# A change to a kernel

A Trainium2 kernel in Tile. Each change is traced through the code before it is run; then its result is given, and at the end why.

## The inputs

From the reference program:

~~~python
D_MODEL = 1024
BATCH = 1
SEQ = 512
DEPTH = 1
CHUNK = 64
POOL_WINDOWS = (2, 4, 8, 16)
N_POOL_GROUPS = len(POOL_WINDOWS)
POOL_WIDTH = D_MODEL // 2
POOL_GROUP_DIM = POOL_WIDTH // N_POOL_GROUPS
SSM_HEAD_DIM = 64
SSM_WIDTH = 3 * D_MODEL // 2
SSM_HEADS = SSM_WIDTH // SSM_HEAD_DIM
SSM_GROUPS = 4
SSM_STATE = 128
CONV_WIDTH = 4
MIX_WIDTH = POOL_WIDTH + SSM_WIDTH
CONV_CHANNELS = SSM_WIDTH + 2 * SSM_GROUPS * SSM_STATE
IN_PROJ_WIDTH = POOL_WIDTH + SSM_WIDTH + CONV_CHANNELS + SSM_HEADS
D_FF = 2816
FFN_RES_WEIGHT = 0.5
N_SUBLAYERS = 3
NORM_EPS = 1e-5
kernel_name = "hybrid_pool_ssd_macaron_adaln_block"
_first_inputs = setup_inputs
~~~

The reference program's inputs, by name, type and shape:

~~~text
x: float32 [1, 512, 1024]
c: float32 [1, 1024]
w_ada: float32 [1, 1024, 9216]
b_ada: float32 [1, 9216]
norm_g: float32 [1, 3, 1024]
ffn1_in: float32 [1, 1024, 5632]
ffn1_out: float32 [1, 2816, 1024]
w_in: float32 [1, 1024, 4632]
w_pool: float32 [1, 4, 128, 128]
pool_scale: float32 [1, 512]
conv_w: float32 [1, 4, 2560]
conv_b: float32 [1, 2560]
dt_bias: float32 [1, 24]
a_log: float32 [1, 24]
d_skip: float32 [1, 24]
ssm_norm_g: float32 [1, 1536]
w_out: float32 [1, 2048, 1024]
ffn2_in: float32 [1, 1024, 5632]
ffn2_out: float32 [1, 2816, 1024]
final_g: float32 [1024]
~~~

## The kernel

This version passes the check below. Parts that the changes do not touch are left out, as marked.

~~~python
from contextlib import ExitStack
import numpy as np
import concourse.bass as bass
import concourse.tile as tile
from concourse import mybir
F32 = mybir.dt.float32
F32R = mybir.dt.float32r
I32 = mybir.dt.int32
AF = mybir.ActivationFunctionType
ALU = mybir.AluOpType
PSUM = bass.MemoryType.PSUM
P = 128
NT = 512
# ... lines 14 to 20 stand in the diff
EPS = 1e-5
NSTART = 3
LATE1 = 2
LATE2 = 2
# ... lines 25 to 37 stand in the diff
WARM3 = 2
BOOST = 2
SUMS_IN = 1
TURN = 7
FILL_IN = 6
SPREAD_IN = 4
LAST_KS = (10, 11, 12, 3, 2, 1, 0, 13, 14, 15)
ORDER = 'd0 B0 C0 x0 x1 x2 B1 z4 C1 x3 z5 x4 x5 B2 z6 C2 x6 z7 x7 x8 z8 z9 B3 C3 x9 z10 x10 x11 z11 p3 p2 p1 p0'
# ... lines 46 to 52 left out
FULL = (0, NT)
HALF_A, HALF_B = (0, HT), (HT, NT)
# ... lines 55 to 69 left out
K_CNT = 256
K_SEL = 282
NCONST = K_SEL + NHEAD
class Weights:
    def __init__(self, nc, pool, units, big):
        self.nc, self.pool, self.units, self.big = nc, pool, units, big
        self.raw, self.split = [], []
# ... lines 77 to 92 stand in the diff
            i = len(self.split)
# ... lines 94 to 104 stand in the diff
                    lo = self.pool.tile([P, KD * P], F32R, name="w_lo", tag="w_lo", bufs=RING)
                r = raw[:, c:c + n]
                nc.scalar.copy(out=hi[:, :n], in_=r)
                if between:
                    between()
# ... lines 110 to 115 stand in the diff
        used = max(u for u in range(len(self.units) + 1) if self.first[u] <= self.done)
# ... lines 117 to 123 stand in the diff
                self.done = self.at
            self.unit += 1
            self.ensure(self.unit + 1)
            self.fill()
        part = self.split[self.unit][self.at - self.first[self.unit]]
        self.at += 1
        return part
    def take(self, n, hold=False):
        return [self.next(hold) for _ in range(n)]
    def release(self, n, fill=True):
        self.done += n
        if fill:
            self.fill()
class Norm:
# ... lines 138 to 143 stand in the diff
        with self.blk.tc.high_priority():
            self.root = self.blk.roots(self.blk.accs[sl], sl, KD * P)
    def stats(self, sl):
        self.rs[sl] = self.blk.spread(self.root)
# ... lines 148 to 154 stand in the diff
        self.blk.nc.scalar.activation(out=xs, in_=xs, func=AF.Copy, scale=self.blk.vec[:, C_FG + k:C_FG + k + 1])
    def finish(self):
        blk, nc = self.blk, self.blk.nc
        chunks = range(HALF_B[0] // P, HALF_B[1] // P)
        n = len(chunks)
        banks = [[blk.bank() for _ in range(2)] for _ in chunks]
        todo = [(k, j) for k in range(KD) for j in range(n)]
        def turn(count):
            for k, j in todo[:count]:
                c = chunks[j]
                o = k % 4 * P
                nc.tensor.transpose(out=banks[j][k // 4][:, o:o + P], in_=blk.x[:, k, c * P:(c + 1) * P],
                                    identity=blk.ident)
            del todo[:count]
        turn(TURN)
        ps = blk.bank()
        for i, acc in enumerate(blk.accs[HALF_B]):
            blk.token_sums(ps, i * n, [acc], chunks)
        turn(len(todo))
        v, y, t, u = blk.root_tiles(n)
        count = KD * P
        V = nc.vector
        V.tensor_scalar(out=v, in0=ps[:, 0:n], scalar1=1.0 / count, scalar2=EPS, op0=ALU.mult, op1=ALU.add)
        V.scalar_tensor_tensor(out=v, in0=ps[:, n:2 * n], scalar=1.0 / count, in1=v, op0=ALU.mult, op1=ALU.add)
        blk.inv_root(v, y, t, u)
        stores = []
        for j, i in ((0, 0), (0, 1), (1, 0), (1, 1)):
            o = blk.big()
# ... lines 183 to 186 left out
            stores.append((blk.a["out1"][j * P:(j + 1) * P, i * NT:(i + 1) * NT], o))
        for dst, o in stores:
            nc.sync.dma_start(out=dst, in_=o)
    def apply(self, sl, k):
        blk = self.blk
        o = blk.x[:, k, slice(*sl)]
        blk.nc.vector.scalar_tensor_tensor(out=o, in0=o, scalar=blk.vec[:, C_FG + k:C_FG + k + 1], in1=self.rs[sl],
                                           op0=ALU.mult, op1=ALU.mult)
        blk.nc.sync.dma_start(out=blk.a["out0"][:, k, :], in_=o)
class Block:
    def __init__(self, ctx, tc, a):
        self.tc, self.nc, self.a = tc, tc.nc, a
        self.sb = ctx.enter_context(tc.tile_pool(name="sb", bufs=1))
        self.ps = ctx.enter_context(tc.tile_pool(name="ps", bufs=1, space=PSUM))
        self.W = Weights(self.nc, self.sb, self.plan(), self.big)
    def big(self, dt=F32):
        return self.sb.tile([P, NT], dt, name="big", tag="big", bufs=NBIG)
    def tmp(self, dt=F32):
        return self.sb.tile([P, NT], dt, name="tmp", tag="tmp", bufs=NTMP)
    def sq(self):
        return self.sb.tile([P, NT], F32, name="sq", tag="sq", bufs=NSQ)
    def bank(self, tag="mm"):
        return self.ps.tile([P, NT], F32, name="ps_" + tag, tag="all", bufs=8)
    def new_act(self):
        return self.big(F32R), self.big(F32R)
    def new_h(self):
        return [self.new_act() for _ in range(KD)]
    def plan(self):
        a = self.a
        u = [(a["w1s"][k], 2 * NSTART, P, False) for k in range(KD)]
        def stream(ap):
            n = ap.shape[1] // P
            for t in range(0, n, KD):
# ... lines 220 to 228 stand in the diff
        ffn(1, NSTART)
        halves(a["w_inH"])
        for kind, i in self.mixer_order():
            if kind == "in":
                u.append((a["w_in"][i], KD, P, False))
            elif kind != "dt" and i == 0:
                stream(a["w_out" + kind[3:]])
        halves(a["ffn2_inH"])
        ffn(2, 2)
        return u
    @staticmethod
    def mixer_order():
        def tile(name):
            kind, i = name[0], int(name[1:])
# ... lines 243 to 262 stand in the diff
        self.nc.scalar.copy(out=hi[:, s], in_=src[:, :n])
        eng = self.nc.gpsimd if pool else self.nc.vector
        eng.tensor_tensor(out=lo[:, s], in0=src[:, :n], in1=hi[:, s].bitcast(F32), op=ALU.subtract)
    def accumulate(self, acc, q):
        self.nc.gpsimd.tensor_tensor(out=acc, in0=acc, in1=q, op=ALU.add)
    def inv_root(self, v, y, t, u):
        V = self.nc.vector
        V.tensor_scalar(out=y.bitcast(I32), in0=v.bitcast(I32), scalar1=-0.5, scalar2=float(0x5F3759DF),
                        op0=ALU.mult, op1=ALU.add)
        V.tensor_tensor(out=t, in0=y, in1=y, op=ALU.mult)
        V.tensor_tensor(out=t, in0=t, in1=v, op=ALU.mult)
        V.tensor_scalar(out=u, in0=t, scalar1=0.375, scalar2=-1.25, op0=ALU.mult, op1=ALU.add)
        V.tensor_tensor(out=u, in0=u, in1=t, op=ALU.mult)
        V.scalar_tensor_tensor(out=y, in0=u, scalar=1.875, in1=y, op0=ALU.add, op1=ALU.mult)
        V.tensor_tensor(out=t, in0=y, in1=y, op=ALU.mult)
        V.scalar_tensor_tensor(out=t, in0=t, scalar=-0.5, in1=v, op0=ALU.mult, op1=ALU.mult)
        V.scalar_tensor_tensor(out=y, in0=t, scalar=1.5, in1=y, op0=ALU.add, op1=ALU.mult)
# ... lines 280 to 284 left out
    def root_tiles(self, n):
        return [self.sb.tile([P, NCHK], F32, name="root", tag="root", bufs=8)[:, :n] for _ in range(4)]
    def roots(self, accs, sl, count):
        chunks = range(sl[0] // P, sl[1] // P)
        ps = self.bank()
# ... lines 290 to 292 left out
        self.nc.vector.tensor_scalar(out=v, in0=ps[:, 0:n], scalar1=1.0 / count, scalar2=EPS,
                                     op0=ALU.mult, op1=ALU.add)
        self.inv_root(v, y, t, u)
        return y
    def spread(self, y):
        n = y.shape[1]
        ps = self.bank()
# ... lines 300 to 303 left out
    def square_into(self, src, sl, acc, first):
        s = slice(*sl)
        if first:
            self.nc.scalar.activation(out=acc[:, s], in_=src, func=AF.Square)
            return
        q = self.sq()[:, :sl[1] - sl[0]]
        self.nc.scalar.activation(out=q, in_=src, func=AF.Square)
        self.accumulate(acc[:, s], q)
    def ada_load(self, k):
        ws = []
        for q in range(4):
            w = self.big()
            self.nc.sync.dma_start(out=w, in_=self.a["ada0"][k, q])
            ws.append(w)
        self.W.load(k + 1)
        return ws
    def ada_first(self, ws):
        nc = self.nc
        pa = self.bank()
        for d in range(KD):
            o = 32 * (d % 4)
            nc.tensor.matmul(pa[o:o + 32, 0:HT], lhsT=self.sc32[:, d, :],
                             rhs=ws[d // 2][:, (d % 2) * HT:(d % 2 + 1) * HT], start=d < 4, stop=d >= 4)
        row = self.tmp()
        nc.scalar.copy(out=row[:, :HT], in_=pa[:, :HT])
        return row
    def ada_turn(self, k, row):
        nc = self.nc
        pt = self.bank()
# ... lines 333 to 336 left out
        nc.vector.tensor_reduce(out=m, in_=pt[:, :HT].rearrange("p (j q r) -> p j q r", j=2, r=32)[:, :, :, 0],
                                axis=mybir.AxisListType.X, op=ALU.add)
        nc.vector.scalar_tensor_tensor(out=self.gs[:, 0, k:k + 1], in0=self.mod[:, 1, k:k + 1],
                                       scalar=self.ng[:, 0, k:k + 1], in1=self.gb[:, k:k + 1],
                                       op0=ALU.mult, op1=ALU.add)
        nc.vector.tensor_tensor(out=m[:, 0:1], in0=m[:, 0:1], in1=self.bada[:, 0, k:k + 1], op=ALU.add)
    def ada_rest(self):
        nc, V = self.nc, self.nc.vector
        steps = [(j, h, q) for j in (2, 4, 3, 5, 7, 6, 8) for h in range(2) for q in range(KD)]
        ws = {}
        def load(i):
            if i < len(steps):
                j, h, q = steps[i]
                ws[i] = self.big()
                nc.sync.dma_start(out=ws[i], in_=self.a["ada"][j - 2, h, q])
        def finish(j):
            m = self.mod[:, j, :]
            V.tensor_tensor(out=m, in0=m, in1=self.bada[:, j, :], op=ALU.add)
            sub, typ = divmod(j, 3)
            if typ == 1:
                V.scalar_tensor_tensor(out=self.gs[:, sub, :], in0=m, scalar=1.0, in1=self.ng[:, sub, :],
                                       op0=ALU.add, op1=ALU.mult)
            elif typ == 2 and sub != 1:
                V.tensor_scalar(out=m, in0=m, scalar1=0.5, scalar2=None, op0=ALU.mult)
        for i in range(PREADA):
            load(i)
        acc = turn = late = None
        for i, (j, h, q) in enumerate(steps):
            load(i + PREADA)
            if late and self.pumps > late[1]:
                finish(late[0])
                late = None
            if turn and self.pumps > turn[1]:
                self.ada_row(*turn[0])
                if turn[0][1] == 1:
                    late = turn[0][0], self.pumps
                turn = None
            if q == 0:
                acc = self.big()
                V.tensor_scalar(out=acc, in0=ws.pop(i), scalar1=self.sc[:, q:q + 1], scalar2=None, op0=ALU.mult)
            else:
                V.scalar_tensor_tensor(out=acc, in0=ws.pop(i), scalar=self.sc[:, q:q + 1], in1=acc,
                                       op0=ALU.mult, op1=ALU.add)
            if q == KD - 1:
                turn = (j, h, acc), self.pumps
            yield
        while self.pumps == turn[1]:
            yield
        self.ada_row(*turn[0])
        at = self.pumps
        if late:
            finish(late[0])
        while self.pumps == at:
            yield
        finish(turn[0][0])
    def ada_row(self, j, h, acc):
        nc = self.nc
        ps = self.bank("y")
# ... lines 395 to 397 left out
        row = self.tmp()
        nc.scalar.copy(out=row[:, 0:P], in_=ps[:, 0:P])
        for i in range(4):
            o = 64 * h + 16 * i
            nc.sync.dma_start(out=self.mod[o:o + 16, j, :],
                                in_=row[32 * i:32 * i + 1, 0:P].rearrange("o (p k) -> o p k", k=KD))
    def pump(self, n):
# ... lines 405 to 422 stand in the diff
            nc.vector.scalar_tensor_tensor(out=lo[:, s], in0=t, scalar=shift, in1=hi[:, s].bitcast(F32),
                                           op0=ALU.add, op1=ALU.subtract)
    def add_out(self, ps, m, sl, gate, stats):
        n = sl[1] - sl[0]
        xs = self.x[:, m, sl[0]:sl[1]]
        self.nc.vector.scalar_tensor_tensor(out=xs, in0=ps[:, :n], scalar=self.mod[:, gate, m:m + 1], in1=xs,
                                            op0=ALU.mult, op1=ALU.add)
        if stats == "last":
# ... lines 431 to 433 left out
        elif stats:
            self.square_into(xs, sl, self.sacc, m == 0)
    def out_full(self, m, acts, gate, stats, mid=None):
        ps = self.bank()
        self.product(ps, None, acts, mid=mid)
        return lambda: self.add_out(ps, m, FULL, gate, stats)
    def out_halves(self, ms, acts, gate, norm, spread):
        nk, n = len(acts), len(ms)
        self.accs = {}
        ws = []
        todo = list(range(KD))
        def stats(time):
            if time >= spread and HALF_A not in norm.rs:
                norm.stats(HALF_A)
        for sl in (HALF_A, HALF_B):
            prev = None
            for i, m in enumerate(ms):
                ps = self.bank()
                if sl == HALF_A:
                    ws.append(self.W.take(nk, hold=True))
                self.product(ps, ws[i], acts, sl, mid=(lambda f: stats(i + f)) if sl == HALF_B else None)
                if prev:
                    self.add_out(*prev, sl, gate, True)
                    if sl == HALF_B:
                        norm.scale(prev[1])
                prev = ps, m
                if sl == HALF_A:
                    self.W.fill(BOOST)
                    continue
                self.W.release(nk, False)
                if i == 0:
                    norm.sums(HALF_A)
                stats(i + 1)
                if HALF_A in norm.rs:
                    for k in todo[:-(-len(todo) // (n - i))]:
                        norm.apply(HALF_A, todo.pop(0))
            with self.tc.high_priority():
                self.add_out(*prev, sl, gate, "last")
# ... lines 472 to 478 stand in the diff
                if sl == HALF_A:
                    self.W.auto = False
                    ws += self.W.take(n, hold=True)
                    self.W.auto = True
                if sl == HALF_A and k == FILL_IN:
                    self.W.fill()
                for i in range(n):
                    self.mm3(pss[i], ws[n * k + i], norm.h[k], sl, k == 0, k == KD - 1)
                if sl == HALF_B and k % 2:
                    self.W.release(2 * n)
                if sl == HALF_A and k == SUMS_IN:
                    norm.sums(HALF_B)
                if sl == HALF_A and k == SPREAD_IN:
                    norm.stats(HALF_B)
# ... lines 493 to 498 stand in the diff
        sa = self.tmp()[:, :n]
        nc.scalar.activation(out=sa, in_=pa[:, :n], func=AF.Silu)
# ... lines 501 to 518 stand in the diff
            for m in range(late if last else KD):
                self.out_full(m, acts, gate, last)()
                self.pump(pumps[1])
            if last:
                self.pump(1000)
                norm = norm()
                for m in range(late):
                    norm.scale(m)
                self.out_halves(range(late, KD), acts, gate, norm, spread)
    def start(self):
        E = mybir.EngineType
        with self.tc.manual_schedule(engines={E.PE, E.Activation, E.DVE, E.Pool, E.SP}):
            return self.first_pairs()
    def first_pairs(self):
        nc, sb, a = self.nc, self.sb, self.a
        V, S = nc.vector, nc.scalar
        vec = sb.tile([P, NVEC], F32, name="vec")
        cst = sb.tile([P, NCONST], F32, name="cst")
        self.wpool = sb.tile([P, NT], F32, name="wpool")
        self.x = sb.tile([P, KD, NT], F32, name="x")
# ... lines 539 to 553 left out
        self.gs = sb.tile([P, 3, KD], F32, name="gs")
        self.sacc = sb.tile([P, NT], F32, name="sacc")
        t = self.tmp()
        S.activation(out=t[:, 0:1], in_=ones[:, 0:1], func=AF.Silu)
        bank = self.bank()
        def warm(n):
            for _ in range(n):
                nc.tensor.matmul(bank[:, 0:P], lhsT=ones, rhs=ones, start=True, stop=True)
        warm(WARM)
        accs = [self.sacc, self.big()]
        self.gb = sb.tile([P, KD], F32, name="gb")
        psum = self.bank()
        for k in range(KD):
            acc = accs[k % 2 or k == 6]
            if k < 2:
                S.activation(out=acc, in_=self.x[:, k, :], func=AF.Square)
            else:
                q = self.tmp()
                S.activation(out=q, in_=self.x[:, k, :], func=AF.Square)
                V.tensor_tensor(out=acc, in0=acc, in1=q, op=ALU.add)
# ... lines 574 to 576 left out
        S.activation(out=self.sc32, in_=vec[:, C_C:C_C + KD].broadcast_to([P, KD, 32]), func=AF.Silu)
        S.activation(out=self.sc, in_=vec[:, C_C:C_C + KD], func=AF.Silu)
        V.scalar_tensor_tensor(out=self.gb, in0=self.bada[:, 1, :], scalar=1.0, in1=self.ng[:, 0, :],
                               op0=ALU.add, op1=ALU.mult)
        self.token_sums(psum, NCHK, [(accs[1], 0)], range(NCHK))
        v, y, t, u = self.root_tiles(NCHK)
        V.tensor_scalar(out=v, in0=psum[:, 0:NCHK], scalar1=1.0 / (KD * P), scalar2=EPS, op0=ALU.mult, op1=ALU.add)
        V.scalar_tensor_tensor(out=v, in0=psum[:, NCHK:2 * NCHK], scalar=1.0 / (KD * P), in1=v,
                               op0=ALU.mult, op1=ALU.add)
        self.inv_root(v, y, t, u)
        loads, rows = {}, {}
        h = self.new_h()
        def load(k):
            if k < KD:
                loads[k] = self.ada_load(k)
            else:
# ... lines 593 to 601 stand in the diff
        first(0)
        rs = self.spread(y)
        warm(WARM3)
        n0 = self.tmp()
        def between():
            self.ada_turn(0, rows[0])
            V.tensor_tensor(out=n0, in0=self.x[:, 0, :], in1=rs, op=ALU.mult)
        self.W.ensure(1, between)
        gs, shift = self.gs[:, 0, 0:1], self.mod[:, 0, 0:1]
        hi, lo = h[0]
        S.activation(out=hi, in_=n0, func=AF.Identity, scale=gs, bias=shift)
        V.scalar_tensor_tensor(out=n0, in0=n0, scalar=gs, in1=hi.bitcast(F32), op0=ALU.mult, op1=ALU.subtract)
        V.tensor_scalar(out=lo, in0=n0, scalar1=shift, scalar2=None, op0=ALU.add)
        pss = [self.bank() for _ in range(2 * NSTART)]
        T = nc.tensor
        for k in range(KD):
            load(k + 3)
            ws = self.W.take(2 * NSTART)
            for i, ps in enumerate(pss):
                if k == 0:
                    T.matmul(ps, lhsT=ws[i][0], rhs=h[0][0], start=True, stop=False)
                    T.matmul(ps, lhsT=ws[i][1], rhs=h[0][0], start=False, stop=False)
                else:
                    self.mm3(ps, ws[i], h[k], FULL, False, k == KD - 1)
                if i == 0 and k == 0:
                    first(1)
                if i == (3 if k == 0 else 1) and k < KD - 1:
                    self.W.ensure(k + 2)
                    prepare(k + 1)
                if k == 0 and i == 2 * NSTART - 1:
                    for w, p in zip(ws, pss):
                        T.matmul(p, lhsT=w[0], rhs=h[0][1], start=False, stop=False)
                if i == 2 * NSTART - 1 and k < KD - 2:
# ... lines 635 to 640 stand in the diff
            self.glu(pss[2 * j], pss[2 * j + 1], FULL, gs[j])
        self.bg, self.pumps = self.ada_rest(), 0
        nc.sync.dma_start(out=cst, in_=a["cst"])
# ... lines 644 to 650 stand in the diff
        u, s = self.big(), self.tmp()
        nc.scalar.mul(out=s, in_=ps, mul=1.0 / win)
        nc.scalar.copy(out=u, in_=ps)
        step = 1
        while step < win:
            d = self.tmp()
            G.tensor_tensor(out=d[:, step:], in0=s[:, step:], in1=s[:, :NT - step], op=ALU.add)
            G.tensor_copy(out=d[:, :step], in_=s[:, :step])
            s, step = d, 2 * step
        e = win - 1
        G.tensor_tensor(out=s[:, :e], in0=s[:, :e], in1=self.cst[:, K_CNT + e - 1 - i:K_CNT + 2 * e - 1 - i], op=ALU.mult)
        G.tensor_tensor(out=u, in0=s, in1=u, op=ALU.subtract)
        return u
    def pool_out(self, i, d, act):
        nc = self.nc
        ps = self.bank("t")
        nc.tensor.matmul(ps, lhsT=self.wpool[:, i * P:(i + 1) * P], rhs=d, start=True, stop=True)
        m = self.tmp()
        nc.scalar.activation(out=m, in_=ps, func=AF.Identity, scale=self.vec[:, C_PS + i:C_PS + i + 1])
        self.split(m, *act)
    def dt_all(self, ps):
        nc, V, S, T = self.nc, self.nc.vector, self.nc.scalar, self.nc.tensor
        sb = self.sb
        raw = self.tmp()
        S.copy(out=raw, in_=ps)
        yield
        pt = self.bank()
        NC = NCHK * NHEAD
        for c in range(NCHK):
            T.matmul(pt[:, c * NHEAD:(c + 1) * NHEAD], lhsT=raw[:, c * P:(c + 1) * P],
# ... lines 681 to 688 left out
        both = sb.tile([P, NCHK + 1, NHEAD], F32, name="both")
        e, ea = both[:, :NCHK], both[:, NCHK]
        V.tensor_copy(out=ea, in_=self.vec[:, C_AL:C_AL + NHEAD])
        V.tensor_tensor(out=xb, in0=pt[:, :NC].rearrange("p (c h) -> p c h", h=NHEAD),
                        in1=rep(self.vec[:, C_DTB:C_DTB + NHEAD]), op=ALU.add)
        V.scalar_tensor_tensor(out=e, in0=xb, scalar=-1.0, in1=xb, op0=ALU.mult, op1=ALU.min)
        S.activation(out=both, in_=both, func=AF.Exp)
        yield
        V.tensor_scalar(out=r, in0=e, scalar1=2.0, scalar2=None, op0=ALU.add)
        V.reciprocal(out=r, in_=r)
        V.tensor_tensor(out=s, in0=e, in1=r, op=ALU.mult)
        V.tensor_tensor(out=s2, in0=s, in1=s, op=ALU.mult)
        V.tensor_scalar(out=p, in0=s2, scalar1=1.0 / 15, scalar2=None, op0=ALU.mult)
        for n in (13, 11, 9, 7, 5, 3):
            V.scalar_tensor_tensor(out=p, in0=p, scalar=1.0 / n, in1=s2, op0=ALU.add, op1=ALU.mult)
        V.scalar_tensor_tensor(out=p, in0=p, scalar=1.0, in1=s, op0=ALU.add, op1=ALU.mult)
        V.tensor_scalar(out=xb, in0=xb, scalar1=0.0, scalar2=None, op0=ALU.max)
        self.dt = col("dt")
        V.scalar_tensor_tensor(out=self.dt, in0=p, scalar=2.0, in1=xb, op0=ALU.mult, op1=ALU.add)
        a2 = self.big().rearrange("p (c h) -> p c h", h=P)
# ... lines 709 to 713 left out
        pc = self.bank("t")
        T.matmul(pc[:, 0:NC], lhsT=self.tri, rhs=a2[:, :, 0:NHEAD], start=True, stop=True)
        pe = self.bank("t")
        T.matmul(pe[:, 0:NC], lhsT=self.ones, rhs=a2[:, :, 0:NHEAD], start=True, stop=True)
        pr = self.bank("t")
        for c in range(NCHK):
            T.matmul(pr[:, c * P:(c + 1) * P], lhsT=a2[:, c, :], rhs=self.tri, start=True, stop=True)
        self.ncs = col("ncs")
        S.mul(out=flat(self.ncs), in_=pc[:, 0:NC], mul=-1.0)
        self.dst = col("dst")
        V.tensor_tensor(out=flat(self.dst), in0=pe[:, 0:NC], in1=flat(self.ncs), op=ALU.add)
        S.activation(out=self.dst, in_=self.dst, func=AF.Exp)
        self.dec = col("dec")
        S.activation(out=flat(self.dec), in_=pe[:, 0:NC], func=AF.Exp)
        self.csr = sb.tile([P, NT], F32R, name="csr")
        S.copy(out=self.csr, in_=pr)
        V.tensor_tensor(out=self.csr[32:56, :], in0=pr[32:56, :], in1=self.csr[32:56, :].bitcast(F32),
                        op=ALU.subtract)
        self.sel = sb.tile([P, NHEAD], F32R, name="sel")
        S.copy(out=self.sel, in_=self.cst[:, K_SEL:K_SEL + NHEAD])
        self.maskr = sb.tile([P, P], F32R, name="maskr")
        S.copy(out=self.maskr, in_=self.cst[:, K_MASK:K_MASK + P])
        self.idr = sb.tile([P, P], F32R, name="idr")
        self.tc.keep_in_program_order(S.copy(out=self.idr, in_=self.ident))
    def conv(self, i, ps):
        V, S = self.nc.vector, self.nc.scalar
        acc = self.big()
        def tap(j):
            return self.cwh[:, 4 * i + j:4 * i + j + 1]
        S.activation(out=acc, in_=ps, func=AF.Identity, scale=tap(3), bias=self.cwh[:, 80 + i:81 + i])
        for s in range(1, 4):
            V.scalar_tensor_tensor(out=acc[:, s:], in0=ps[:, :NT - s], scalar=tap(3 - s), in1=acc[:, s:],
                                   op0=ALU.mult, op1=ALU.add)
        t = self.tmp()
        S.activation(out=t, in_=acc, func=AF.Tanh)
        V.scalar_tensor_tensor(out=acc, in0=t, scalar=1.0, in1=acc, op0=ALU.add, op1=ALU.mult)
        return acc
    def silu_z(self, i, ps, sl):
        n = sl[1] - sl[0]
        if i not in self.z:
            self.z[i] = self.big()
# ... lines 755 to 764 left out
    def head(self, g):
        S, T, c_ = self.nc.scalar, self.nc.tensor, self.c_
# ... lines 767 to 771 left out
        S.copy(out=btok, in_=pt)
# ... lines 773 to 776 left out
        S.copy(out=sc, in_=pt)
        self.grp[g] = {"btok": btok, "sc": sc, "ct": ct, "y": []}
    def one(self, p):
        V, S, T, G, c_, v4 = self.nc.vector, self.nc.scalar, self.nc.tensor, self.nc.gpsimd, self.c_, self.v4
# ... lines 781 to 800 left out
        V.tensor_tensor(out=v4(xd), in0=v4(pt), in1=heads(self.dt), op=ALU.mult)
        xe = st["xe"] = self.tmp()
        V.tensor_tensor(out=v4(xe[:, :3 * P]), in0=v4(xd[:, :3 * P]), in1=heads(self.dst, 0, 3), op=ALU.mult)
# ... lines 804 to 806 left out
        G.tensor_copy(out=selp, in_=self.cst[:, K_SEL + h0:K_SEL + h0 + 2].broadcast_to([P, 2, 64]))
    def two(self, p):
        V, S, T, c_, v4 = self.nc.vector, self.nc.scalar, self.nc.tensor, self.c_, self.v4
# ... lines 810 to 822 left out
        s = st["s"] = self.tmp()
        S.copy(out=s[:, c_(0)], in_=pst[:, c_(0)])
        ec = st["ec"] = self.tmp()
        S.activation(out=ec[:, :3 * P], in_=pe[:, :3 * P], func=AF.Exp)
        for c in (1, 2):
            V.tensor_tensor(out=v4(s[:, c_(c)]), in0=v4(s[:, c_(c - 1)]), in1=heads(self.dec, c, c + 1), op=ALU.mult)
            V.tensor_tensor(out=s[:, c_(c)], in0=s[:, c_(c)], in1=pst[:, c_(c)], op=ALU.add)
        V.scalar_tensor_tensor(out=xs, in0=xs, scalar=self.vec[:, C_DS + p:C_DS + p + 1], in1=yd,
                               op0=ALU.mult, op1=ALU.add)
    def three(self, p):
        V, S, T, G, c_ = self.nc.vector, self.nc.scalar, self.nc.tensor, self.nc.gpsimd, self.c_
        st, gr = self.pair_st.pop(p), self.grp[p // 3]
        y, ec = st["xs"], st["ec"]
        yo = self.bank("y")
        for c in range(3):
            T.matmul(yo[:, c_(c)], lhsT=st["s"][:, c_(c)], rhs=gr["ct"][:, c_(c + 1)], start=True, stop=True)
        V.tensor_tensor(out=ec[:, :3 * P], in0=ec[:, :3 * P], in1=yo[:, :3 * P], op=ALU.mult)
        self.accumulate(y[:, P:], ec[:, :3 * P])
        G.tensor_tensor(out=y, in0=y, in1=self.z.pop(p), op=ALU.mult)
        gr["y"].append(y)
    def squares(self, p):
        gr = self.grp[p // 3]
        if p % 3 == 0:
            gr["acc"] = self.big()
        self.square_into(gr["y"][p % 3], FULL, gr["acc"], p % 3 == 0)
    def group_sums(self, g):
        gr = self.grp[g]
        gr["root"] = self.roots([(gr["acc"], 0)], FULL, 4 * 3 * P)
    def group_norm(self, g):
        gr = self.grp.pop(g)
        rs = self.spread(gr["root"])
        for i, y in enumerate(gr["y"]):
            q = 3 * g + i
            self.nc.vector.scalar_tensor_tensor(out=y, in0=y, scalar=self.sgh[:, q:q + 1], in1=rs,
                                                op0=ALU.mult, op1=ALU.mult)
            self.acts[4 + q] = self.new_act()
            self.split(y, *self.acts[4 + q])
    def mixer(self, norm, after):
        V = self.nc.vector
        self.z, self.convd, self.grp, self.pair_st = {}, {}, {}, {}
        acts = self.acts = {}
        h = norm.h
# ... lines 865 to 872 left out
        self.in_halves(4, norm, z_halves)
        plan = []
        def at(time, f, *args):
            plan.append((time, f, args))
            plan.sort(key=lambda e: e[0])
        def until(time):
            while plan and plan[0][0] <= time:
                _, f, args = plan.pop(0)
                f(*args)
        for p, s in enumerate(STARTS):
# ... lines 883 to 885 left out
            for d, f in zip(STAGES, (self.one, self.two, self.three, self.squares)):
# ... lines 887 to 890 left out
        def pool(i, ps):
            d = self.pool_mix(i, ps)
            def later():
                acts[i] = self.new_act()
                self.pool_out(i, d, acts[i])
# ... lines 896 to 898 left out
        for n, (kind, i) in enumerate(order):
            until(n)
            if kind in ("dt", "in"):
                ps = self.bank()
                if kind == "dt":
                    for part in range(2):
                        for k in range(KD):
                            o = 32 * (k % 4)
                            self.nc.tensor.matmul(ps[o:o + 32, :], lhsT=self.wdt[:, k * 32:(k + 1) * 32],
                                                  rhs=h[k][part].bitcast(F32), start=part == 0 and k < 4,
                                                  stop=part == 1 and k >= 4)
# ... lines 910 to 913 left out
                self.product(ps, None, h, mid=lambda f: until(n + f))
                if i < 4:
                    at(n + EVAC, pool, i, ps)
                elif i < 16:
                    at(n + EVAC, self.silu_z, i - 4, ps, FULL)
                else:
                    at(n + EVAC, conv, i - 16, ps)
            else:
                ks = range(4, 10) if kind == "outA" else LAST_KS
                at(n + 1, self.out_full(i, [acts[k] for k in ks], 5, kind == "outB", lambda f: until(n + f)))
        until(len(order))
# ... lines 925 to 944 stand in the diff
    m, l = np.arange(P)[:, None], np.arange(P)[None, :]
    c[:, K_TRI:K_TRI + P] = m <= l
    c[:, K_MASK:K_MASK + P] = np.where(m <= l, 0.0, -1e30)
    at = K_CNT
    for win in (2, 4, 8, 16):
        c[:, at:at + win - 1] = win / np.arange(1, win, dtype=np.float32)
# ... lines 951 to 954 left out
def arrange(inputs):
    v = {n: np.asarray(a) for n, a in inputs.items()}
    a = {}
    a["x"] = v["x"][0].T.reshape(KD, P, NT).transpose(1, 0, 2)
    def cols(t):
        return t.reshape(-1, P).T
# ... lines 961 to 966 left out
    assert a["vec"].shape == (P, NVEC)
    a["cst"] = constants()
    wa = v["w_ada"][0].reshape(KD, P, 9, KD, P)
    a["ada0"] = wa[:, :, 0:2].transpose(3, 1, 0, 2, 4).reshape(KD, P, 4, NT).transpose(0, 2, 1, 3)
    a["ada"] = wa[:, :, 2:].transpose(2, 0, 1, 4, 3).reshape(7, KD, P, 2, NT).transpose(0, 3, 1, 2, 4)
# ... lines 972 to 977 left out
    a["w1s"] = a["ffn1_in"][:2 * NSTART].reshape(2 * NSTART, P, KD, P).transpose(2, 1, 0, 3).reshape(KD, P, -1)
    a["ffn2_in"] = w_in(v["ffn2_in"])
    for f in (1, 2):
        for i, (p0, p1) in enumerate(PORTIONS):
            a["ffn%d_out%d" % (f, i)] = w_out(v["ffn%d_out" % f], range(p0, p1))
# ... lines 983 to 987 left out
    a["ffn2_inH"] = a["ffn2_in"][0:4].reshape(4, P, 4, 2, P).transpose(2, 1, 3, 0, 4).reshape(4, P, KD * P)
    a["w_dt"] = np.zeros((P, KD, 32), np.float32)
    a["w_dt"][:, :, :NHEAD] = wi[:, 36 * P:].reshape(KD, P, NHEAD).transpose(1, 0, 2)
    a["w_dt"] = a["w_dt"].reshape(P, -1)
    a["w_pool"] = v["w_pool"][0].transpose(1, 0, 2).reshape(P, NT)
    return {n: np.ascontiguousarray(t) for n, t in a.items()}
# ... lines 994 to 1000 stand in the diff
        aps[name] = nc.dram_tensor("in_%s_dram" % name, t.shape, mybir.dt.from_np(t.dtype), kind="ExternalInput").ap()
    aps["out0"] = nc.dram_tensor("out_0_dram", (P, KD, HT), F32, kind="ExternalOutput").ap()
    aps["out1"] = nc.dram_tensor("out_1_dram", (HT, KD * P), F32, kind="ExternalOutput").ap()
    with tile.TileContext(nc) as tc, tc.manual_schedule(engines={mybir.EngineType.PE}), ExitStack() as ctx:
        Block(ctx, tc, aps).run()
    r = run_bass_kernel_spmd(nc, [arrays], core_ids=[0])
    first, second = (r.results[0]["out_%d_dram" % i] for i in range(2))
    return np.concatenate([first.transpose(1, 0, 2).reshape(KD * P, HT).T, second])[None]
~~~

## The check

Each version is built for the chip and then run in the instruction-level simulator with its race detector on. The run must end, and the outputs must be finite and agree with the reference within bounds. A version can fail by a data race, a semaphore race, a deadlock, NaN or inf, wrong values, a read of memory that it has not written, or a refusal by the build. The simulator fills memory that was never written with NaN and refuses most reads of bytes that still belong to an earlier tile. Tile gives a tile its slot at its first write; tiles of one tag take their slots in the order in which the code first writes them, while other ready work may be reordered; a deadlock over slots is found when the kernel is built.

## Change 1, to the kernel above

~~~diff
--- before.py
+++ after.py
@@ -14,7 +14,7 @@
 HT = 256
 KD = 8
 NPAIR = 22
-PORTIONS = ((0, 8), (8, 16), (16, 22))
+PORTIONS = ((0, 6), (6, 11), (11, 16), (16, 22))
 NHEAD = 24
 NG = 4
 NCHK = 4
@@ -25,13 +25,15 @@
 MLATE = 5
 SPREAD1, SPREAD2, SPREAD3 = 3.6, 1.8, 2.4
 RING = 5
-RAW = 3
+RAW = 4
+NSUM = 2
+LOADS = 5
 AHEAD = 3
-NBIG = 50
+NBIG = 51
 NSQ = 2
 NTMP = 8
 PREADA = 5
-PUMPS = (6, 1)
+PUMPS = (4, 3)
 WARM = 22
 WARM1 = 0
 WARM2 = 3
@@ -77,16 +79,39 @@
         self.first, self.ring = [0], [0]
         for _, count, _, extra in units:
             self.first.append(self.first[-1] + count)
-            self.ring.append(self.ring[-1] + (not extra))
+            self.ring.append(self.ring[-1] + (extra is not True))
         self.at = self.done = 0
         self.unit = -1
         self.auto = False
+        self.rawout = self.sumout = 0
+    def raw_tile(self, ap):
+        raw = self.pool.tile([P, KD * P], F32, name="w_raw", tag="w_raw", bufs=RAW)
+        self.nc.sync.dma_start(out=raw[:, :ap.shape[1]], in_=ap)
+        return raw
+    def sums(self, a, b):
+        G = self.nc.gpsimd
+        t = self.pool.tile([P, 2, NT], F32, name="w_sum", tag="w_sum", bufs=NSUM)
+        a11, a12, a21, a22 = a[:, :NT], a[:, NT:], b[:, :NT], b[:, NT:]
+        G.tensor_tensor(out=t[:, 0], in0=a21, in1=a22, op=ALU.add)
+        G.tensor_tensor(out=t[:, 1], in0=t[:, 0], in1=a11, op=ALU.subtract)
+        G.tensor_tensor(out=a21, in0=a11, in1=a21, op=ALU.subtract)
+        return t
     def load(self, upto):
         while len(self.raw) < min(upto, len(self.units)):
-            ap, count, width, _ = self.units[len(self.raw)]
-            raw = self.pool.tile([P, KD * P], F32, name="w_raw", tag="w_raw", bufs=RAW)
-            self.nc.sync.dma_start(out=raw[:, :count * width], in_=ap)
-            self.raw.append(raw)
+            ap, count, width, extra = self.units[len(self.raw)]
+            if extra in (True, False):
+                if self.rawout + 1 > RAW:
+                    return
+                self.rawout += 1
+                self.raw.append(self.raw_tile(ap))
+            elif extra == 0.5:
+                if self.rawout + 2 > RAW or self.sumout + 1 > NSUM:
+                    return
+                self.rawout += 2
+                self.sumout += 1
+                a, b = self.raw_tile(ap[0]), self.raw_tile(ap[1])
+                t = self.sums(a, b)
+                self.raw += [a, t.rearrange("p c n -> p (c n)"), b, (a[:, NT:], t[:, 1])]
     def ensure(self, upto, between=None):
         nc = self.nc
         while len(self.split) < min(upto, len(self.units)):
@@ -94,11 +119,14 @@
             _, count, width, extra = self.units[i]
             self.load(i + 1)
             raw, self.raw[i] = self.raw[i], None
+            if extra == 3.5:
+                raw, second = raw
+                nc.gpsimd.tensor_tensor(out=raw, in0=raw, in1=second, op=ALU.subtract)
             parts = []
-            step = NT if extra else KD * P
+            step = NT if extra is True else KD * P
             for c in range(0, count * width, step):
                 n = min(step, count * width - c)
-                if extra:
+                if extra is True:
                     hi, lo = self.big(F32R), self.big(F32R)
                 else:
                     hi = self.pool.tile([P, KD * P], F32R, name="w_hi", tag="w_hi", bufs=RING)
@@ -110,6 +138,11 @@
                 nc.vector.tensor_tensor(out=lo[:, :n], in0=r, in1=hi[:, :n].bitcast(F32), op=ALU.subtract)
                 parts += [(hi[:, j:j + width], lo[:, j:j + width]) for j in range(0, n, width)]
             self.split.append(parts)
+            if extra in (True, False):
+                self.rawout -= 1
+            elif extra == 3.5:
+                self.rawout -= 2
+                self.sumout -= 1
     def fill(self, more=0):
         if not self.auto:
             return
@@ -117,7 +150,7 @@
         want = min(self.unit + 1 + AHEAD + more, len(self.units))
         while len(self.split) < want and self.ring[len(self.split) + 1] - self.ring[used] <= RING:
             self.ensure(len(self.split) + 1)
-        self.load(min(self.unit + AHEAD + RAW + more, len(self.split) + RAW))
+        self.load(min(self.unit + AHEAD + LOADS + more, len(self.split) + LOADS))
     def next(self, hold=False):
         if self.first[self.unit + 1] == self.at:
             if not hold:
@@ -138,6 +171,7 @@
     def __init__(self, blk, sub):
         self.blk, self.sub, self.rs = blk, sub, {}
         self.h = [None] * KD
+        self.whole = [None] * KD
     def scale(self, k):
         pass
     def sums(self, sl):
@@ -148,7 +182,11 @@
     def apply(self, sl, k):
         if self.h[k] is None:
             self.h[k] = self.blk.new_act()
-        self.blk.modulate(self.sub, k, sl, self.rs[sl], self.h, k % 2 == 1)
+            if self.sub == 2:
+                self.whole[k] = self.blk.big()
+        self.blk.modulate(self.sub, k, sl, self.rs[sl], self.h, k % 2 == 1, self.whole[k])
+    def combine(self):
+        return [self.blk.combine(k, self.whole) for k in range(KD // 2)]
 class Final(Norm):
     def scale(self, k):
         xs = self.blk.x[:, k, slice(*HALF_B)]
@@ -220,9 +258,11 @@
                 e = min(t + KD, n)
                 u.append((ap[:, t * P:e * P], e - t, P, False))
         def ffn(f, first):
+            w = a["ffn%d_in" % f]
             for pi, (p0, p1) in enumerate(PORTIONS):
-                for t in range(2 * max(p0, first), 2 * p1):
-                    u.append((a["ffn%d_in" % f][t], KD, P, False))
+                for j in range(max(p0, first), p1):
+                    u.append(((w[2 * j], w[2 * j + 1]), KD, P, 0.5))
+                    u.extend((None, n, P, part) for n, part in ((KD, 1.5), (KD, 2.5), (KD // 2, 3.5)))
                 stream(a["ffn%d_out%d" % (f, pi)])
         def halves(ap):
             u.extend((ap[i], KD, P, True) for i in range(4))
@@ -243,20 +283,72 @@
             return ("dt", 0) if kind == "d" else ("in", {"p": 0, "z": 4, "x": 16, "B": 28, "C": 32}[kind] + i)
         return ([tile(n) for n in ORDER.split()] + [("outA", m) for m in range(KD)]
                 + [("outB", m) for m in range(MLATE)])
-    def mm3(self, ps, w, act, sl, first, last):
+    def mm3(self, ps, w, act, sl, first, last, again=False):
         hi, lo = w
         ahi, alo = act
         s = slice(*sl)
         o = ps[0:hi.shape[1], 0:sl[1] - sl[0]]
         T = self.nc.tensor
-        T.matmul(o, lhsT=hi, rhs=ahi[:, s], start=first, stop=False)
-        T.matmul(o, lhsT=hi, rhs=alo[:, s], start=False, stop=False)
-        T.matmul(o, lhsT=lo, rhs=ahi[:, s], start=False, stop=last)
+        T.matmul(o, lhsT=hi, rhs=ahi[:, s], start=first, stop=False, skip_group_check=again)
+        T.matmul(o, lhsT=hi, rhs=alo[:, s], start=False, stop=False, skip_group_check=again)
+        T.matmul(o, lhsT=lo, rhs=ahi[:, s], start=False, stop=last, skip_group_check=again)
     def product(self, ps, ws, acts, sl=FULL, mid=None):
         for k, act in enumerate(acts):
             if mid:
                 mid(k / len(acts))
             self.mm3(ps, ws[k] if ws else self.W.next(), act, sl, k == 0, k == len(acts) - 1)
+    def combine(self, k, src):
+        G, V = self.nc.gpsimd, self.nc.vector
+        a, b = src[k], src[k + KD // 2]
+        la, lb = slice(*HALF_A), slice(*HALF_B)
+        t, u = self.tmp(), self.tmp()
+        V.tensor_tensor(out=t[:, la], in0=a[:, lb], in1=a[:, la], op=ALU.subtract)
+        V.tensor_tensor(out=t[:, lb], in0=b[:, lb], in1=t[:, la], op=ALU.subtract)
+        G.tensor_tensor(out=u[:, la], in0=b[:, lb], in1=a[:, lb], op=ALU.subtract)
+        G.tensor_tensor(out=u[:, lb], in0=b[:, la], in1=t[:, lb], op=ALU.subtract)
+        both = self.new_act(), self.new_act()
+        self.split(t, *both[0])
+        self.split(u, *both[1])
+        return both
+    def quad(self, h, tq):
+        V, S, W = self.nc.vector, self.nc.scalar, self.W
+        n = KD // 2
+        low, up = h[:n], h[n:]
+        t12, t34 = [t[0] for t in tq], [t[1] for t in tq]
+        def block(ps, ws, acts, sl, first):
+            for k in range(n):
+                self.mm3(ps, ws[k], acts[k], sl, first and k == 0, k == n - 1, True)
+        x, y, z = self.bank(), self.bank("t"), self.bank("y")
+        one, two = self.tmp(), self.tmp()
+        la, lb = slice(*HALF_A), slice(*HALF_B)
+        wa = W.take(2 * n, hold=True)
+        block(x, wa[:n], low, HALF_A, True)
+        S.copy(out=one[:, la], in_=x[:, la])
+        block(y, wa[n:], up, HALF_A, True)
+        V.tensor_tensor(out=one[:, la], in0=one[:, la], in1=y[:, la], op=ALU.add)
+        W.release(2 * n, False)
+        ws = W.take(2 * n, hold=True)
+        block(x, ws[n:], t12, HALF_B, False)
+        S.copy(out=one[:, lb], in_=x[:, la])
+        block(z, ws[:n], t12, HALF_A, True)
+        S.copy(out=two[:, lb], in_=z[:, la])
+        W.release(2 * n, False)
+        wb = W.take(2 * n, hold=True)
+        block(x, wb[:n], t34, HALF_A, False)
+        V.tensor_tensor(out=two[:, lb], in0=two[:, lb], in1=x[:, la], op=ALU.add)
+        block(z, W.take(n, hold=True), up, HALF_B, False)
+        V.tensor_tensor(out=one[:, lb], in0=one[:, lb], in1=z[:, la], op=ALU.add)
+        block(x, wb[n:], t34, HALF_B, False)
+        W.release(3 * n)
+        return one, two, x
+    def quad_pair(self, h, tq, g):
+        V, S = self.nc.vector, self.nc.scalar
+        one, two, x = self.quad(h, tq)
+        la, lb = slice(*HALF_A), slice(*HALF_B)
+        S.activation(out=one, in_=one, func=AF.Silu)
+        V.tensor_tensor(out=two[:, lb], in0=one[:, lb], in1=two[:, lb], op=ALU.mult)
+        V.tensor_tensor(out=two[:, la], in0=one[:, la], in1=x[:, la], op=ALU.mult)
+        self.split(two, *g)
     def split(self, src, hi, lo, sl=FULL, pool=False):
         s = slice(*sl)
         n = sl[1] - sl[0]
@@ -405,18 +497,18 @@
         self.pumps += 1
         for _ in range(n):
             next(self.bg, None)
-    def modulate(self, sub, k, sl, rs, h, pool):
+    def modulate(self, sub, k, sl, rs, h, pool, whole=None):
         nc = self.nc
         n = sl[1] - sl[0]
         s = slice(*sl)
         gs, shift = self.gs[:, sub, k:k + 1], self.mod[:, 3 * sub, k:k + 1]
         hi, lo = h[k]
         t = self.tmp()[:, :n]
-        if pool:
+        if pool or whole is not None:
             nc.vector.tensor_tensor(out=t, in0=self.x[:, k, s], in1=rs, op=ALU.mult)
-            h32 = self.tmp()[:, :n]
+            h32 = self.tmp()[:, :n] if whole is None else whole[:, s]
             nc.scalar.activation(out=h32, in_=t, func=AF.Identity, scale=gs, bias=shift)
-            self.split(h32, hi, lo, sl, pool=True)
+            self.split(h32, hi, lo, sl, pool=pool)
         else:
             nc.vector.scalar_tensor_tensor(out=t, in0=self.x[:, k, s], scalar=gs, in1=rs, op0=ALU.mult, op1=ALU.mult)
             nc.scalar.activation(out=hi[:, s], in_=t, func=AF.Identity, bias=shift)
@@ -472,7 +564,7 @@
             if sl == HALF_B:
                 norm.scale(prev[1])
     def in_halves(self, n, norm, finish):
-        ws = []
+        ws, tq = [], None
         for sl in (HALF_A, HALF_B):
             pss = [self.bank() for _ in range(n)]
             for k in range(KD):
@@ -493,6 +585,9 @@
                     for kk in range(KD):
                         norm.apply(HALF_B, kk)
             finish(pss, sl)
+            if sl == HALF_A and norm.sub == 2:
+                tq = norm.combine()
+        return tq
     def glu(self, pa, pb, sl, g):
         nc = self.nc
         n = sl[1] - sl[0]
@@ -501,18 +596,12 @@
         g32 = self.tmp()[:, :n]
         nc.vector.tensor_tensor(out=g32, in0=sa, in1=pb[:, :n], op=ALU.mult)
         self.split(g32, g[0], g[1], sl)
-    def pair(self, h, g):
-        pa = self.bank()
-        self.product(pa, None, h)
-        pb = self.bank("t")
-        self.product(pb, None, h)
-        self.glu(pa, pb, FULL, g)
-    def ffn(self, h, gs, j, gate, norm, late, spread, pumps=(0, 0)):
+    def ffn(self, h, tq, gs, j, gate, norm, late, spread, pumps=(0, 0)):
         for pi, (p0, p1) in enumerate(PORTIONS):
             if pi:
                 gs = {i: self.new_act() for i in range(p0, p1)}
             for i in range(max(p0, j), p1):
-                self.pair(h, gs[i])
+                self.quad_pair(h, tq, gs[i])
                 self.pump(pumps[0])
             acts = [gs[i] for i in range(p0, p1)]
             last = pi == len(PORTIONS) - 1
@@ -593,9 +682,17 @@
                 self.W.load(k + 1)
         def first(k):
             rows[k] = self.ada_first(loads.pop(k))
+        sums, tq = {}, []
+        def whole(k):
+            sums[k] = self.big()
+            nc.gpsimd.tensor_tensor(out=sums[k], in0=h[k][0].bitcast(F32), in1=h[k][1].bitcast(F32), op=ALU.add)
+            if k >= KD // 2:
+                tq.append(self.combine(k - KD // 2, sums))
         def prepare(k):
             self.ada_turn(k, rows[k])
             self.modulate(0, k, FULL, rs, h, False)
+            if k > 1:
+                whole(k - 2)
         for k in range(3):
             load(k)
         warm(WARM2)
@@ -635,6 +732,7 @@
                     first(k + 2)
             if k > 5:
                 self.W.ensure(k + 4)
+                whole(k)
         self.W.auto = True
         gs = {j: self.new_act() for j in range(*PORTIONS[0])}
         for j in range(NSTART):
@@ -644,7 +742,7 @@
         nc.sync.dma_start(out=self.wpool, in_=a["w_pool"])
         self.wdt = sb.tile([P, KD * 32], F32, name="wdt")
         nc.sync.dma_start(out=self.wdt, in_=a["w_dt"])
-        return h, gs
+        return h, tq, gs
     def pool_mix(self, i, ps):
         nc, G = self.nc, self.nc.gpsimd
         win = 2 << i
@@ -925,20 +1023,20 @@
         assert not plan
         self.out_halves(range(MLATE, KD), [acts[k] for k in ks], 5, after(), SPREAD2)
     def run(self):
-        h, gs = self.start()
+        h, tq, gs = self.start()
         norms = {}
         def norm(sub):
             norms[sub] = Norm(self, sub)
             return norms[sub]
-        self.ffn(h, gs, NSTART, 2, lambda: norm(1), LATE1, SPREAD1, PUMPS)
+        self.ffn(h, tq, gs, NSTART, 2, lambda: norm(1), LATE1, SPREAD1, PUMPS)
         self.mixer(norms[1], lambda: norm(2))
         gs = {j: self.new_act() for j in range(*PORTIONS[0])}
         def glu_halves(pss, sl):
             for i in range(2):
                 self.glu(pss[2 * i], pss[2 * i + 1], sl, gs[i])
-        self.in_halves(4, norms[2], glu_halves)
+        tq = self.in_halves(4, norms[2], glu_halves)
         final = Final(self, 0)
-        self.ffn(norms[2].h, gs, 2, 8, lambda: final, LATE2, SPREAD3)
+        self.ffn(norms[2].h, tq, gs, 2, 8, lambda: final, LATE2, SPREAD3)
         final.finish()
 def constants():
     c = np.zeros((P, NCONST), np.float32)
@@ -994,7 +1092,7 @@
 def kernel(**inputs):
     import concourse.bacc as bacc
     from concourse.bass_utils import run_bass_kernel_spmd
-    nc = bacc.Bacc("TRN2", target_bir_lowering=False, num_devices=1)
+    nc = bacc.Bacc("TRN2", target_bir_lowering=False, num_devices=1, dynamic_dma_scratch_size=1024)
     arrays, aps = {}, {}
     for name, t in arrange(inputs).items():
         arrays["in_%s_dram" % name] = t
~~~

### Trace

1. Hunks in order.
- Constants: `PORTIONS` goes from three to four, (0,6) (6,11) (11,16) (16,22). `RAW` 3→4, new `NSUM=2` and `LOADS=5`, `NBIG` 50→51, `PUMPS` (6,1)→(4,3).
- `Weights`: `raw_tile`, `sums` (tag `w_sum`, Pool), counters `rawout`/`sumout`, unit kinds 0.5, 1.5, 2.5, 3.5. `ensure`, `fill` and `load` follow.
- `Norm`: `whole` tiles (tag `big`) for sub 2, and `combine`.
- `plan`: four units per pair instead of two tiles.
- `mm3`: `skip_group_check`. New `combine`, `quad`, `quad_pair` (tags `tmp`, `big`, three PSUM banks).
- `modulate`: optional `whole`. `in_halves`: returns `tq`. `pair` is removed and `ffn` takes `tq`.
- `first_pairs`: `sums`, `tq`, `whole`. `run` passes `tq`. The DMA scratch is set to 1024.

2. Algebra. `sums` makes S1=a21+a22, S2=S1−a11 and S3=a11−a21 in place in `b`. `ensure` at 3.5 makes S4=a12−S2 in `a`. `combine` makes T1=b12−b11, T2=b22−T1, T3=b22−b12 and b21−T2.
In `quad`, x is a11·b11; `one[:, la]` takes x plus a12·b21, which is C11. x then adds S2·T2, and `one[:, lb]` copies it. z is S1·T1, copied to `two[:, lb]`. x adds S3·T3, and `two[:, lb]` becomes C22. z adds S4·b22, and `one[:, lb]` becomes C12. x finally adds a22·(b21−T2), giving C21. All four blocks are right, and `quad_pair` pairs gate and up halves correctly.

3. PSUM in `quad`. x, y and z are separate banks; `start` is set only on the first block of each (`first and k == 0`). Does a later block with `start=False` still add after an engine read? The Trainium skill's PSUM page says engine accesses leave the written-bits alone and `last_mm` has no effect, so it adds. Tile orders the copy before the next matmul on the same bank. Whether the builder takes `skip_group_check` is not shown by the printed lines.

4. Raw tiles. Can `ensure` index `self.raw[i]` when `load` returned early? When unit i is not loaded, every loaded unit is already split, because the four entries of a pair are appended together. So `rawout` and `sumout` are 0 and the load proceeds. `a` and `b` stay counted until 3.5, after the last reads of both in code; at most 4 raw and 2 sum tiles are out. This closes at `self.rawout -= 2`.

5. Parts and ring. Counts 8, 8, 8, 4 match `take(2n)` three times and `take(n)` with n=4. Releases are 8, 8 and 12. At the first quad, `done` still stands at `first[7]`, 6 parts behind, since the held take does not set it; this only makes `fill` cautious. The next non-hold `next` in an output product resets it by `self.done = self.at`. No early slot reuse follows.

6. `big` slots. In ffn1, h 16 + tq 16 + first portion 12 = 44. `ada_rest` holds up to 6 loads plus one or two accumulators, so 51 or 52. When the 52nd must wait, the old accumulator is freed by `ada_row` on PE, which needs nothing behind that wait, and only PE is scheduled manually there. In the ffn2 entry, h 16 + weight halves 16 + gs 4 + tq 16 = 52 against 51; the last waits for HALF_B matmuls, which do not read `tq`. No cycle is found. During `start`, with every engine manual, the live total stays near 40.

7. Space. `w_raw` adds 4 KiB, `w_sum` 8 KiB, `big` 2 KiB: 14 KiB per partition. The scratch shrinks from 16 KiB (the Trainium skill's SBUF page) to 1 KiB if the argument counts bytes per partition, 15 KiB back. The full total cannot be formed.

8. First use of `tq` in `start`. `whole(0)` comes at `prepare(2)`; `whole(5)` at `prepare(7)`, then `whole(6)` and `whole(7)` at the ends of trips 6 and 7. `combine(0)` runs at `whole(4)`, with `sums[0]` and `sums[4]` both written. The four entries exist before any quad.

9. `PORTIONS` and `PUMPS` together. The generator `ada_rest` writes `self.mod[:, 2, :]`, the gate of ffn1, in steps 0 to 15 (h=0 in 0–7, h=1 in 8–15). `ada_row` is issued only in a later pump (`self.pumps > turn[1]`), and `finish(2)` in a pump after that.
In the old code, pairs 3 to 7 gave five pumps of 6 steps. Step 15 falls in pump 3, `ada_row(2, 1)` in pump 4, `finish(2)` in pump 5. The first `out_full` follows. It was just in time.
Is the new count still enough? The first portion ends at 6, and `NSTART` is 3, so only pairs 3, 4 and 5 run, each followed by `self.pump(pumps[0])` with 4:
- pump 1: steps 0–3;
- pump 2: steps 4–7, `turn` set for h=0;
- pump 3: step 8 issues `ada_row(2, 0, acc)`, then steps 9–11.
So 12 steps are done, step 15 not reached, and neither `ada_row(2, 1)` nor `finish(2)` issued.

10. The read that follows. `self.out_full(m, acts, gate, last)()` for m=0 runs before its own `self.pump(pumps[1])`. It calls `add_out`, with `scalar=self.mod[:, gate, m:m + 1]` and gate 2, over all 128 partitions.
Who wrote those bytes? `ada_row` writes `self.mod[o:o + 16, j, :]` with `o = 64 * h + 16 * i`: h=0 covers partitions 0–63 only. Partitions 64–127 of row 2 are written by h=1, which comes later in code. Could Tile repair it? Tile orders accesses by the code's order; a write traced after the read becomes a write-after-read, not a producer. Could another writer exist? `ada_turn` touches the first modulation rows (`self.mod[:, 1, k:k + 1]`, and `m` is finished with `self.bada[:, 0, ...]`), and `finish` has not run. The allocation of `mod` is left out; no printed line clears it.

11. Follow-up. Steps 12–14 come after m=0, 15–17 after m=1, so the row for h=1 is issued after m=2's product. `add_out` for m=0, 1 and 2 therefore reads the gap, and several further columns miss the bias and the 0.5 of `finish(2)`. Even if the tile had been cleared, the first columns of x would be wrong.

12. Weighing. Step 9 is certain on every schedule, since it follows from the traced order. It is met at the first output of ffn1. The forecast is a read of never-written bytes of `mod` in partitions 64–127; the NaN fill would be the same fault.

Verdict before the run: it reads memory that it has not written, or goes out of bounds (chance of passing: 4 in 100).

### Result

The version read memory that it had not written, or went out of bounds.

~~~text
RuntimeError: Attempt to read data for sbuf tensor mod_82 (id: 13) accessed memory that's partially uninitialized
~~~

## Trying a fix

Step 9 found this fault: three pumps of 4 reach only step 11 of `ada_rest`. The message's "partially uninitialized" `mod_82` fits step 10's gate read, since `ada_row(2, 1)` has not been traced. A repair must supply both rows and `finish(2)` before the first `out_full`, in separate pumps; two entry pumps do this without touching portions or `PUMPS`.

~~~diff
--- before.py
+++ after.py
@@ -1025,4 +1025,6 @@
     def run(self):
         h, tq, gs = self.start()
+        self.pump(8)
+        self.pump(4)
         norms = {}
         def norm(sub):
~~~

Entry pumps run steps 0–7 and 8–11, with row h=0 issued at step 8. Pair 3 reaches step 15, pair 4 issues row h=1, and pair 5 runs `finish(2)` before the first output. All 112 steps still end inside ffn1. The new loads precede `gs[3]` in `big`, yet only about 45 of 51 slots are live there. The matmuls of row h=0 now precede pair 3 without a cycle. Untested remain the SBUF total and the later slot pressure. Chance of passing: 77 in 100.

The patched version passed the check.

The run confirms that the two entry pumps get gate row 2 written and finished before its first read; this cures the fault and keeps the four portions and `PUMPS`; a chip was not tried. It gives up the pairs that stood before the h=0 row's matmuls on PE. Calls in `ffn` before the outputs are another place. "Untested remain the SBUF total" is false: the failing version was already built.

## Why change 1 failed

The rule comes from the code: a write traced after the read cannot feed it. The original kernel was protected by five pumps of 6 before the first output, with row h=1 in the fourth and `finish(2)` in the fifth. A chip would give wrong values too: for m=0 to 2, half of the gate's partitions would hold bytes that the kernel never wrote, and every column up to m=3 would lack the bias and the 0.5.

The trace in hindsight. Step 9 decided it, and its count for the original kernel also holds.

Step 11 is false in "several further columns miss the bias": row h=1 is issued in the pump after m=2 and `finish(2)` in the pump after m=3, so beyond m=0, 1 and 2 only m=3 misses it.

Step 3 left open whether the builder takes `skip_group_check`, and step 7 the space total; both are settled for the build, since the error came from a run. The slot question of step 6 is settled the same way for the failing version, and the patched version passed with its earlier loads. Step 10 rested on the left-out allocation of `mod`, which the message confirms is not fully cleared.

To carry over. When a change shortens a portion or alters how many background steps run per pump, recount by hand at which pump the last half of the gate row and its finishing step are issued, against the first output that reads that gate.
